# A change to a kernel

A Trainium2 kernel in raw Bass. Each change is traced through the code before it is run; then its result is given, and at the end why.

## The inputs

From the reference program:

~~~python
D_MODEL = 1024
BATCH = 1
SEQ = 256
DEPTH = 2
MEM_LEN = 256
CONV_DIM = 512
CONV_WIDTH = 3
MLA_HEADS = 8
QK_NOPE_DIM = 64
QK_ROPE_DIM = 32
V_HEAD_DIM = 64
Q_RANK = 384
KV_RANK = 256
ROPE_BASE = 10000.0
Q_BLOCK = 128
XATTN_HEADS = 4
XATTN_HEAD_DIM = D_MODEL // XATTN_HEADS
N_EXPERTS = 64
TOP_K = 8
N_GROUPS = 8
TOPK_GROUPS = 4
EXPERT_DIM = 256
SHARED_DIM = 256
ROUTE_SCALE = 2.5
LN_EPS = 1e-5
RMS_EPS = 1e-6
DEEPNORM_ALPHA = (2 * DEPTH) ** 0.25
DEEPNORM_BETA = (8 * DEPTH) ** -0.25
IN_SPLIT_SIZES = (CONV_DIM, CONV_DIM, CONV_DIM, Q_RANK, KV_RANK, QK_ROPE_DIM, D_MODEL, D_MODEL)
IN_DIM = 3 * CONV_DIM + Q_RANK + KV_RANK + QK_ROPE_DIM + 2 * D_MODEL
kernel_name = 'hybrid_conv_mla_memxattn_moe_deepnorm'
~~~

The reference program's inputs, by name, type and shape:

~~~text
x: float32 [1, 256, 1024]
mem: float32 [1, 256, 1024]
positions: int32 [1, 256]
w_in: float32 [2, 1024, 4256]
w_conv: float32 [2, 3, 1, 512]
w_conv_out: float32 [2, 512, 1024]
q_norm: float32 [2, 384]
w_uq: float32 [2, 384, 768]
kv_norm: float32 [2, 256]
w_uk: float32 [2, 256, 512]
w_uv: float32 [2, 256, 512]
w_attn_out: float32 [2, 512, 1024]
w_mix_out: float32 [2, 1024, 1024]
ln1_g: float32 [2, 1024]
ln1_b: float32 [2, 1024]
w_xq: float32 [2, 1024, 1024]
w_xk: float32 [2, 1024, 1024]
w_xv: float32 [2, 1024, 1024]
w_xo: float32 [2, 1024, 1024]
ln2_g: float32 [2, 1024]
ln2_b: float32 [2, 1024]
w_router: float32 [2, 1024, 64]
router_bias: float32 [2, 64]
w_gate: float32 [2, 64, 1024, 256]
w_up: float32 [2, 64, 1024, 256]
w_down: float32 [2, 64, 256, 1024]
ws_gate: float32 [2, 1024, 256]
ws_up: float32 [2, 1024, 256]
ws_down: float32 [2, 256, 1024]
ln3_g: float32 [2, 1024]
ln3_b: float32 [2, 1024]
~~~

## The kernel

This version passes the check below. Parts that the changes do not touch are left out, as marked.

~~~python
from contextlib import ExitStack
import numpy as np
import concourse.bass as bass
from concourse import mybir
ALU = mybir.AluOpType
ACT = mybir.ActivationFunctionType
AX_X = mybir.AxisListType.X
F32 = mybir.dt.float32
F32R = mybir.dt.float32r
I32 = mybir.dt.int32
P = 128
D_MODEL = 1024
SEQ = 256
DEPTH = 2
MEM_LEN = 256
CONV_DIM = 512
CONV_WIDTH = 3
HEADS = 8
NOPE = 64
ROPE = 32
HALF_ROPE = ROPE // 2
QK = NOPE + ROPE
V_DIM = 64
# ... lines 24 to 27 left out
X_DIM = D_MODEL // X_HEADS
EXPERTS = 64
TOP_K = 8
GROUPS = 8
TOP_GROUPS = 4
EXPERT_DIM = 256
ROUTE_SCALE = 2.5
LN_EPS = 1e-5
RMS_EPS = 1e-6
ALPHA = (2 * DEPTH) ** 0.25
MLA_SCALE = QK ** -0.5
X_SCALE = X_DIM ** -0.5
TT = SEQ // P
KC = D_MODEL // P
# ... lines 42 to 53 stand in the diff
TAKEN = 3e30
IN_B, IN_C, IN_H = 0, CONV_DIM, 2 * CONV_DIM
# ... lines 56 to 65 left out
WORK = 4
# ... lines 67 to 72 left out
BANK_USES = [len(range(b, n_jobs, WORK)) for b in range(WORK)]
def job(stage, i=0):
    assert i < JOBS[stage]
    n = FIRST_JOB[stage] + i
    return n % WORK, SETUP_USES + n // WORK + 1
LOADS = ["cq", "ckv_uv", "c", "h", "b", "uq_uk", "ga0", "ga1", "gb0", "gb1", "conv_out", "attn_out",
         "mix0", "mix1", "xk0", "xk1", "xq0", "xq1", "xv0", "xv1", "xo0", "xo1", "shared", "down_router"]
DENSE_USES = len(LOADS) // RING
# ... lines 81 to 85 left out
PAR_BIAS = PAR_LN + 6 * KC
# ... lines 87 to 89 left out
def build_trunk(nc, x, mem, positions, w_in, w_conv, w_conv_out, q_norm, w_uq, kv_norm, w_uk, w_uv,
                w_attn_out, w_mix_out, ln1_g, ln1_b, w_xq, w_xk, w_xv, w_xo, ln2_g, ln2_b,
                w_router, router_bias, w_gate, w_up, w_down, ws_gate, ws_up, ws_down, ln3_g, ln3_b, out):
    with ExitStack() as ctx:
        def sb(name, shape, dt=F32):
            return ctx.enter_context(nc.sbuf_tensor(name, shape, dt))
# ... lines 96 to 110 stand in the diff
        cos = sb("cos", [P, TT, HALF_ROPE])
        sin = sb("sin", [P, TT, HALF_ROPE])
        small = sb("small", [P, 96])
        rounds = sb("rounds", [1, DEPTH], I32)
        bodies = sb("bodies", [1, DEPTH + 1], I32)
# ... lines 116 to 121 left out
        moments = small[:, 54:58]
        ln_rstd = small[:, 90:92]
        ln_shift = small[:, 92:94]
# ... lines 125 to 127 left out
        gate_sum = sb("gate_sum", [P, TT])
        busiest = sb("busiest", [P, 4])
        bodies_f = sb("bodies_f", [1, 2])
        penalty = sb("penalty", [P, TT * GROUPS])
# ... lines 132 to 146 stand in the diff
            n = int(np.prod(shape))
            v = arena[:, at:at + n]
            if len(shape) == 2:
                return v.rearrange("p (a b) -> p a b", a=shape[0])
            if len(shape) == 3:
                return v.rearrange("p (a b c) -> p a b c", a=shape[0], b=shape[1])
            return v
        K = 1024
        gb = view(0, 2, D_MODEL)
        XN = view(16 * K, TT, D_MODEL)
# ... lines 157 to 168 left out
        S = view(6 * K, HEADS, 3 * P)
# ... lines 170 to 183 left out
        centred = view(2 * K, TT, D_MODEL)
        sharedT = view(2 * K, 2, SEQ)
        shared_act = view(2 * K + 512, 2, SEQ)
# ... lines 187 to 193 left out
        cmp_a = view(3 * K + 896, TT * GROUPS, GROUPS)
# ... lines 195 to 205 stand in the diff
        moe_sum = [ctx.enter_context(nc.psum_tensor(f"moe_sum{b}", [P, BANK], F32)) for b in range(4)]
# ... lines 207 to 209 left out
        small_loaded = sem("small_loaded")
# ... lines 211 to 221 stand in the diff
        dve_order = sem("dve_order")
# ... lines 223 to 233 left out
        moments_ready = sem("moments_ready")
        ln_rstd_ready = sem("ln_rstd_ready")
        ln_shift_ready = sem("ln_shift_ready")
        norm_ready = [sem("norm_ready_0"), sem("norm_ready_1")]
        ln_loaded = sem("ln_loaded")
        ln_applied = sem("ln_applied")
        layer_done = sem("layer_done")
        xmax_ready = sem("xmax_ready")
        xprobs_ready = sem("xprobs_ready")
        chosen_ready = sem("chosen_ready")
# ... lines 244 to 247 left out
        gate_up_done = sem("gate_up_done")
        silu_ready = sem("silu_ready")
        hid_ready = sem("hid_ready")
        gated_filled = sem("gated_filled")
        gated_ready = sem("gated_ready")
        selT_ready = sem("selT_ready")
        slot_gate_ready = sem("slot_gate_ready")
# ... lines 255 to 257 left out
        gather_ready = [sem("gather_ready_a"), sem("gather_ready_b")]
        down_filled = [sem("down_filled_0"), sem("down_filled_1")]
# ... lines 260 to 264 left out
        def alone(eng, s, value):
            eng.wait_ge(s, value)
            eng.sem_inc(passed, 1)
        def ordered(eng, s):
            n, last = [0], [None]
            def step(ins):
                n[0] += 1
                last[0] = (s, n[0])
                return ins.then_inc(s, 1)
            def tell(ins, semaphore, value):
                last[0] = (semaphore, value)
                return ins.then_inc(semaphore, 1)
            def take(ins, l, stage, i=0):
                b, k = job(stage, i)
                return tell(ins, taken[b], l * BANK_USES[b] + k)
            def settle():
                if last[0]:
                    eng.wait_ge(*last[0])
# ... lines 283 to 288 left out
        def wait_filled(eng, l, stage, i=0):
            b, n = job(stage, i)
            eng.wait_ge(filled[b], l * BANK_USES[b] + n)
            return work[b]
        def wait_taken(eng, l, stage, count=None, first=0):
# ... lines 294 to 297 left out
            for b, n in last.items():
                eng.wait_ge(taken[b], l * BANK_USES[b] + n)
        def chunks(slot, k, n, at=0):
# ... lines 301 to 306 stand in the diff
        @block.sync
        def _(sp):
            x2, m2 = x.rearrange("o s d -> (o s) d"), mem.rearrange("o s d -> (o s) d")
            sp.dma_start(mem_sb, m2.rearrange("(t p) d -> p t d", p=P)).then_inc(mem_loaded, 16)
            sp.dma_start(X[:, :, :], x2.rearrange("(t p) d -> p t d", p=P)).then_inc(x_loaded, 16)
            sp.wait_ge(small_loaded, SMALL_LOADS * 16)
            sp.wait_ge(consts_ready, 1)
# ... lines 314 to 360 left out
            def wait_read(l, n):
                if LOADS[n] == "down_router":
                    alone(sp, shared_down, l + 1)
                else:
                    b, k = job(*last_job[LOADS[n]])
                    alone(sp, filled[b], l * BANK_USES[b] + k)
            def load_ln(l, g, b, which):
                sp.wait_ge(ln_applied, l * 3 + which + 1)
                for j, w in ((0, g), (1, b)):
                    sp.dma_start(gb[:, j, :], w[bass.ds(l, 1)].rearrange("o d -> (o d)").partition_broadcast(P)
                                 ).then_inc(ln_loaded, 16)
# ... lines 372 to 384 stand in the diff
                        load_ln(l, ln1_g, ln1_b, 0)
# ... lines 386 to 439 stand in the diff
            sp.dma_start(out_tiles[:, 0, :], X[:, 0, :]).then_inc(out_stored, 16)
            sp.wait_ge(ln_applied, 3 * DEPTH + 1)
            sp.dma_start(out_tiles[:, 1, :], X[:, 1, :]).then_inc(out_stored, 16)
            sp.wait_ge(out_stored, 32)
        @block.gpsimd
        def _(pool):
            step, tell, take, settle, restart = ordered(pool, pool_order)
# ... lines 447 to 453 stand in the diff
            for i in range(HALF_ROPE):
                f = float(np.float32(ROPE_BASE) ** np.float32(-i / HALF_ROPE))
                step(pool.memset(inv_freq[:, i:i + 1], f))
# ... lines 457 to 472 stand in the diff
            pool.dma_start(par_all[:, :, PAR_BIAS:], router_bias.partition_broadcast(P)).then_inc(norm_loaded, 16)
            restart()
            pool.sem_inc(ln_applied, 1)
            def inverse_root(dst, src, eps, ready):
                step(pool.tensor_scalar(dst, src, eps, None, ALU.add))
                settle()
                pool.tensor_tensor(dst, dst, minus_half[:, :], ALU.pow).then_inc(ready, 1)
            with pool.Fori(0, DEPTH) as l:
# ... lines 481 to 490 stand in the diff
                        settle()
                        pool.tensor_scalar(ln_shift[:, t:t + 1], ln_shift[:, t:t + 1], -1.0, None, ALU.mult
# ... lines 493 to 495 left out
                    for half in range(2):
                        pool.wait_ge(norm_ready[half], l * 6 + 2 * which + 4)
                    pool.wait_ge(ln_loaded, (l * 3 + which + 1) * 32)
# ... lines 499 to 514 left out
        def _(pe):
# ... lines 516 to 538 left out
            def accumulate(dst, pairs, l=None, arriving=None):
                for k, (a, b) in enumerate(pairs):
                    if arriving and k % 2 == 0:
                        bank, n = job(arriving, k // 2)
                        if n > seen.get(bank, -1):
                            pe.wait_ge(taken[bank], l * BANK_USES[bank] + n)
# ... lines 545 to 552 stand in the diff
                for c in range(2):
# ... lines 554 to 556 left out
                mm.then_inc(filled[b], 1)
# ... lines 558 to 585 left out
            with pe.Fori(0, DEPTH) as l:
# ... lines 587 to 747 left out
                for b in range(WORK):
                    last = SETUP_USES + max(n for n in range(n_jobs) if n % WORK == b) // WORK + 1
                    if last > seen.get(b, -1):
# ... lines 751 to 756 stand in the diff
                    if c >= 2:
                        pe.wait_ge(gather_ready[c % 2], before * (KC // 2) + c // 2)
                    gather(c, (3, 1)[c % 2])
                    if c == 1:
# ... lines 761 to 766 stand in the diff
                            rows = slice(q * SLOTS, (q + 1) * SLOTS)
                            mm = pe.matmul(moe_sum[2 * (q % TT) + half][:, :], selT[rows, b, k, :],
# ... lines 769 to 771 left out
                def scatter_straight(b, k, pairs):
                    for half in range(2):
                        pe.wait_ge(hi_ready[half], pairs)
                        pe.wait_ge(lo_ready[half], pairs)
                    scatter(b, k, ((0, 0), (1, 0), (2, 1), (3, 1))).then_inc(straight_done, 1)
                def scatter_crossed(b, k, pairs):
# ... lines 778 to 807 stand in the diff
                            scatter_straight((b - (k == 0)) % 2, (k - 1) % BATCH, pairs + q)
                        if k == 0:
                            pe.wait_ge(sel_ready, batch + (b + 2))
                        pe.wait_ge(gather_ready[1], (batch + (b + 1)) * (KC // 2) + k)
                        gather(2 * k, 3)
                        pe.wait_ge(hid_ready, pairs + (q + 1))
                        for c in range(2):
                            mm = pe.transpose(work[0][:, c * P:(c + 1) * P], hid[:, c * P:(c + 1) * P], ident[:, :])
                        mm.then_inc(hidT_filled, 1)
# ... lines 817 to 830 stand in the diff
                            pe.wait_ge(sel_gate_ready, batch + (b + 2))
# ... lines 832 to 837 stand in the diff
                with pe.Fori(0, more) as r:
# ... lines 839 to 849 left out
        def _(act):
# ... lines 851 to 863 left out
            def norm_transposed(l, stage, which):
                for i in (0, 2):
                    w = wait_filled(act, l, stage, i)
                    for c in range(2):
                        k = PAR_LN + 2 * which * KC + 2 * i + c
                        ins = act.activation(XT[:, 2 * i + c, :], w[:, c * SEQ:(c + 1) * SEQ], ACT.Identity,
                                             scale=par[:, k:k + 1], bias=par[:, k + KC:k + KC + 1])
                        if c == 0:
                            step(ins)
                    take(ins, l, stage, i)
# ... lines 874 to 880 stand in the diff
            with act.Fori(0, DEPTH) as l:
                base = act.value_load(bodies[0:1, bass.ds(l, 1)], min_val=0, max_val=4 * BODIES * DEPTH)
# ... lines 883 to 968 left out
                w = wait_filled(act, l, "shared", 0)
                take(act.activation(shared_act, w[:, :].rearrange("p (m t) -> p m t", m=2), ACT.Silu),
                     l, "shared", 0)
                act.wait_ge(ln_applied, l * 3 + 3)
                for t in range(TT):
# ... lines 974 to 1000 stand in the diff
                                take_gated(batch + (b + 2))
# ... lines 1002 to 1006 left out
        def _(dve):
            step, tell, take, settle, restart = ordered(dve, dve_order)
            def then(ins):
                step(ins)
                settle()
            for b in range(WORK):
# ... lines 1013 to 1018 stand in the diff
            for t in range(TT):
                for half in range(2):
                    cols = slice(half * BANK, (half + 1) * BANK)
                    dve.tensor_copy(XN[:, t, cols], X[:, t, cols]).then_inc(norm_ready[half], 1)
            dve.wait_ge(small_loaded, SMALL_LOADS * 16)
            dve.wait_ge(consts_ready, 2)
# ... lines 1025 to 1043 left out
            def add_and_normalize(l, stage, which):
                dve.wait_ge(ln_applied, l * 3 + which + 1)
# ... lines 1046 to 1081 stand in the diff
                                                      scalar=ln_rstd[:, t:t + 1], in1=gb[:, 1, :],
                                                      op0=ALU.mult, op1=ALU.add),
                             (layer_done if t == 0 else ln_applied), (l + 1 if t == 0 else l * 3 + 4))
            def norm_transposed(l, stage, which):
                for i in (1, 3):
                    w = wait_filled(dve, l, stage, i)
                    for c in range(2):
                        k = PAR_LN + 2 * which * KC + 2 * i + c
                        ins = dve.tensor_scalar(XT[:, 2 * i + c, :], w[:, c * SEQ:(c + 1) * SEQ],
# ... lines 1091 to 1095 left out
            with dve.Fori(0, DEPTH) as l:
# ... lines 1097 to 1167 left out
                    take(dve.tensor_copy(kT[0:QK, 4 * g:4 * g + 4, t * P:(t + 1) * P],
                                         w[0:QK, :].rearrange("p (h t) -> p h t", h=4)), l, "qkT", i)
# ... lines 1170 to 1179 stand in the diff
                    step(dve.tensor_reduce(row_max[:, hs, 1], S[:, hs, P:3 * P], AX_X, ALU.max))
# ... lines 1181 to 1271 left out
                tell(dve.tensor_scalar(chosen, marked, TAKEN, None, ALU.is_equal), chosen_ready, l + 1)
# ... lines 1273 to 1284 stand in the diff
                                       gate_sum[:, :].unsqueeze(2).to_broadcast([P, TT, EXPERTS]), ALU.mult))
# ... lines 1286 to 1308 left out
                def build_gated(first, count):
                    dve.wait_ge(sel_ready, count)
                    dve.tensor_tensor(
                        sel_gate[:, :, :, :, :].rearrange("p k e t s -> p (k e t) s"),
                        sel[:, :, :, :, :].rearrange("p k e t s -> p (k e t) s").bitcast(F32),
                        gates[:, first, :].rearrange("p e t -> p (e t)").unsqueeze(2).to_broadcast([P, 2 * BATCH * TT, SLOTS]),
# ... lines 1315 to 1325 stand in the diff
                build_gated(slice(0, 2 * BATCH), before + 1)
# ... lines 1327 to 1332 left out
                with dve.Fori(0, more) as r:
                    with dve.Fori(0, BODIES) as i:
                        pairs = dve.snap((base + r * BODIES + i) * BODY_PAIRS)
                        batch = dve.snap((base + r * BODIES + i) * 2 + l)
                        for q in range(BODY_PAIRS):
                            b, k = q // BATCH, q % BATCH
                            upcoming = bass.ds(i * (4 * BATCH) + (b + 1) * 2 * BATCH, 2 * BATCH)
                            if k == 0:
                                dve.wait_ge(gather_filled[1], (batch + (b + 1)) * (KC // 2))
# ... lines 1342 to 1348 stand in the diff
                            dve.tensor_copy(hidT, work[0][:, 0:2 * P].rearrange("p (c s) -> p c s", c=2)
# ... lines 1350 to 1352 left out
                            for half in range(2):
                                cols = slice(half * BANK, (half + 1) * BANK)
                                dve.wait_ge(hi_ready[half], pairs + (q + 1))
# ... lines 1356 to 1387 left out
~~~

## The check

Each version is built for the chip and then run in the instruction-level simulator with its race detector on. The run must end, and the outputs must be finite and agree with the reference within bounds. A version can fail by a data race, a semaphore race, a deadlock, NaN or inf, wrong values, a read of memory that it has not written, or a refusal by the build. The simulator fills memory that was never written with NaN and refuses most reads of bytes that still belong to an earlier tile.

## Change 1, to the kernel above

~~~diff
--- before.py
+++ after.py
@@ -42,12 +42,13 @@
 BANK = 512
 SLOT = KC * BANK
 RING = 6
+UNITS = 8
 SLOTS = 32
 PAIRS = EXPERTS // 2
 BATCH = 4
 BODY_PAIRS = 2 * BATCH
 BODIES = PAIRS // BODY_PAIRS
-RING_USES = BODY_PAIRS // 2
+RING_USES = 3 * BODY_PAIRS // UNITS
 PADDED = EXPERTS + 2 * BATCH
 MASKED = -1e30
 FAR = 1e4
@@ -96,15 +97,15 @@
         def sem(name):
             return ctx.enter_context(nc.semaphore(name))
         ring = sb("ring", [P, RING, SLOT])
-        X = sb("X", [P, TT, D_MODEL])
         memT = sb("memT", [P, KC, MEM_LEN])
         pos = sb("pos", [P, PADDED, TT])
         gates = sb("gates", [P, PADDED, TT])
-        gated = sb("gated", [P, BATCH, P])
+        hidden = sb("hidden", [P, 2 * EXPERT_DIM])
+        xg_more = sb("xg_more", [P, KC // 2, BATCH * P])
         slot_gate = sb("slot_gate", [P, 2, BATCH])
         ident = sb("ident", [P, P])
         earlier = sb("earlier", [P, P])
-        mask = sb("mask", [P, 3 * P])
+        ident_r = sb("ident_r", [P, P], F32R)
         iota = sb("iota", [P, SLOTS])
         par_all = sb("par_all", [P, DEPTH, N_PAR])
         par = sb("par", [P, N_PAR])
@@ -132,15 +133,15 @@
         stats = sb("stats", [P, TT, 12])
         minus_half = sb("minus_half", [P, 1])
         inv_freq = sb("inv_freq", [P, HALF_ROPE])
-        with nc.sbuf_tensor("XT", [P, KC, SEQ], F32) as XT, nc.sbuf_tensor("arena", [P, 18 * 1024], F32) as arena:
+        with (nc.sbuf_tensor("X", [P, TT, D_MODEL], F32) as X, nc.sbuf_tensor("XT", [P, KC, SEQ], F32) as XT,
+              nc.sbuf_tensor("arena", [P, 18 * 1024], F32) as arena):
             pass
+        out_hi = sb("out_hi", [P, D_MODEL], F32R)
+        out_lo = sb("out_lo", [P, D_MODEL], F32R)
         sel = sb("sel", [P, BATCH, 2, TT, SLOTS], F32R)
         sel_gate = sb("sel_gate", [P, BATCH, 2, TT, SLOTS])
         selT = sb("selT", [P, 2, BATCH, P], F32R)
-        sb("below_out", [P, 10 * 1024])
-        out_hi = sb("out_hi", [P, D_MODEL], F32R)
-        out_lo = sb("out_lo", [P, D_MODEL], F32R)
-        sb("below_x", [P, 2 * 1024])
+        sb("below_x", [P, 14 * 1024])
         x_lo = sb("x_lo", [P, TT, D_MODEL], F32R)
         x_hi = sb("x_hi", [P, TT, D_MODEL], F32R)
         def view(at, *shape):
@@ -195,11 +196,15 @@
         cmp_b = view(4 * K, TT * GROUPS, GROUPS)
         before_group = view(4 * K + 128, GROUPS, GROUPS)
         ones = view(4 * K + 256, P)
-        xg = [view(2 * K + b * 4 * K, KC, BATCH * P) for b in range(2)]
-        ahead = view(6 * K, 2, SLOT)
-        act_gate = view(12 * K, EXPERT_DIM)
-        hid = view(12 * K + 256, EXPERT_DIM)
-        hidT = view(12 * K + 512, 2, P)
+        xg_first, xg_second = view(2 * K, KC, BATCH * P), view(0, KC // 2, BATCH * P)
+        xg = [[xg_first[:, c, :] for c in range(KC)],
+              [(xg_second if c < KC // 2 else xg_more)[:, c % (KC // 2), :] for c in range(KC)]]
+        ahead = view(6 * K, UNITS - RING, SLOT)
+        unit = [ring[:, u, :] if u < RING else ahead[:, u - RING, :] for u in range(UNITS)]
+        hid = hidden[:, 0:EXPERT_DIM]
+        hidT = hidden[:, EXPERT_DIM:].rearrange("p (c s) -> p c s", c=2)
+        gated = hidden[:, :].rearrange("p (k t) -> p k t", k=BATCH)
+        mask = view(0, 3 * P)
         mem_sb = view(0, TT, D_MODEL)
         ang = view(2 * K, 8, TT * HALF_ROPE)
         work = [ctx.enter_context(nc.psum_tensor(f"work{b}", [P, BANK], F32)) for b in range(WORK)]
@@ -211,11 +216,12 @@
         norm_loaded = sem("norm_loaded")
         ident_ready = sem("ident_ready")
         consts_ready = sem("consts_ready")
+        ident_r_ready = sem("ident_r_ready")
+        mask_ready = sem("mask_ready")
         angles_ready = sem("angles_ready")
         sines_ready = sem("sines_ready")
         rope_ready = sem("rope_ready")
-        slot_loaded = [sem(f"slot_loaded{s}") for s in range(RING)]
-        ahead_loaded = sem("ahead_loaded")
+        slot_loaded = [sem(f"slot_loaded{s}") for s in range(UNITS)]
         filled = [sem(f"filled{b}") for b in range(WORK)]
         taken = [sem(f"taken{b}") for b in range(WORK)]
         act_order = sem("act_order")
@@ -301,6 +307,8 @@
             return ring[:, slot, at:at + k * n].rearrange("p (k n) -> p k n", k=k)
         def in_chunks(x, t):
             return x[:, t, :].rearrange("p (q c) -> p c q", c=KC)
+        def in_rows(x, t):
+            return x[:, t, :].rearrange("p (c q) -> p q c", c=KC)
         def by_chunk(x, t):
             return x[:, t, :].rearrange("p (c q) -> p c q", c=KC)
         block = ctx.enter_context(nc.Block())
@@ -372,13 +380,19 @@
             e_gate = w_gate.rearrange("l e (p k) f -> (l e) p k f", k=KC)
             e_up = w_up.rearrange("l e (p k) f -> (l e) p k f", k=KC)
             e_down = w_down.rearrange("l e (k p) d -> (l e) p k d", p=P)
+            def wait_unit_read(m, pairs, halves):
+                q, part = divmod(m - UNITS, 3)
+                if part == 2:
+                    alone(sp, down_filled[1], pairs + (q + 1))
+                else:
+                    alone(sp, gate_up_done, halves + (2 * q + part + 1))
             more, start = sp.alloc_register("sp_rounds"), sp.alloc_register("sp_start")
             with sp.Fori(0, DEPTH) as l:
                 base = sp.value_load(bodies[0:1, bass.ds(l, 1)], min_val=0, max_val=4 * BODIES * DEPTH)
                 for n, name in enumerate(LOADS):
                     s = n % RING
                     if n < RING:
-                        alone(sp, down_filled[1] if s % 3 == 2 else gate_up_done, base * BODY_PAIRS + (1 + s // 3))
+                        wait_unit_read(UNITS * RING_USES + s, base * BODY_PAIRS, base * (2 * BODY_PAIRS))
                     else:
                         wait_read(l, n - RING)
                     if name == "xq1":
@@ -386,54 +400,49 @@
                     for dst, src in sources(name, l, s):
                         sp.dma_start(dst, src).then_inc(slot_loaded[s], 16)
                 load_ln(l, ln2_g, ln2_b, 1)
-                def load_gate_up(dst, expert, loaded):
-                    at = bass.ds(expert, 1)
-                    for h, w in enumerate((e_gate, e_up)):
-                        sp.dma_start(dst[:, h * SLOT // 2:(h + 1) * SLOT // 2].rearrange("p (k n) -> p k n", k=KC),
-                                     w[at].rearrange("o p k f -> (o p) k f")).then_inc(loaded, 16)
-                def load_down(s, pair_first):
-                    for e in range(2):
-                        sp.dma_start(chunks(s, 2, D_MODEL, e * SLOT // 2),
-                                     e_down[bass.ds(pair_first + e, 1)].rearrange("o p k d -> (o p) k d")
-                                     ).then_inc(slot_loaded[s], 16)
-                first = sp.snap(l * EXPERTS)
-                for e in range(2):
-                    wait_read(l, len(LOADS) - RING + e)
-                    sp.sem_inc(slot_loaded[e], 32)
-                    load_gate_up(ring[:, e, :], first + (4 + e), slot_loaded[e])
+                def load_unit(m, pair_first):
+                    u, part = m % UNITS, m % 3
+                    for i in range(2):
+                        if part == 2:
+                            dst = unit[u][:, i * SLOT // 2:(i + 1) * SLOT // 2].rearrange("p (k n) -> p k n", k=2)
+                            src = e_down[bass.ds(pair_first + i, 1)].rearrange("o p k d -> (o p) k d")
+                        else:
+                            dst = unit[u].rearrange("p (w e k n) -> p w e k n", w=2, e=2, k=KC // 2)[:, i]
+                            src = (e_gate, e_up)[i][bass.ds(pair_first, 2), :, part * (KC // 2):(part + 1) * (KC // 2), :
+                                                    ].rearrange("e p k f -> p e (k f)")
+                            dst = dst.rearrange("p e k n -> p e (k n)")
+                        sp.dma_start(dst, src).then_inc(slot_loaded[u], 16)
+                first = [sp.snap(l * EXPERTS + 2 * q) for q in range(BODY_PAIRS)]
+                for m in (0, 1):
+                    wait_read(l, len(LOADS) - RING + m)
+                    load_unit(m, first[0])
                 b, n = job("xpT", JOBS["xpT"] - 1)
                 alone(sp, filled[b], l * BANK_USES[b] + n)
-                load_gate_up(ahead[:, 0, :], first, ahead_loaded)
-                wait_read(l, len(LOADS) - RING + 2)
-                load_down(2, first)
-                wait_read(l, len(LOADS) - RING + 3)
-                load_gate_up(ahead[:, 1, :], first + 1, ahead_loaded)
-                load_gate_up(ring[:, 3, :], first + 2, slot_loaded[3])
-                wait_read(l, len(LOADS) - RING + 4)
-                load_gate_up(ring[:, 4, :], first + 3, slot_loaded[4])
-                wait_read(l, len(LOADS) - RING + 5)
-                load_down(5, first + 2)
-                def load_pair(l, i, j, pairs, gate_up=True):
-                    pair_first = sp.snap(l * EXPERTS + i * 4 + 2 * j)
-                    for e in range(2):
-                        if gate_up:
-                            sp.wait_ge(gate_up_done, pairs + (j + 1))
-                            load_gate_up(ring[:, 3 * j + e, :], pair_first + e, slot_loaded[3 * j + e])
-                    sp.wait_ge(down_filled[1], pairs + (j + 1))
-                    load_down(3 * j + 2, pair_first)
-                pairs = sp.snap(base * BODY_PAIRS + 2)
-                load_pair(l, 1, 0, pairs, gate_up=False)
-                load_pair(l, 1, 1, pairs)
+                load_unit(6, first[2])
+                for m in (2, 3):
+                    wait_read(l, len(LOADS) - RING + m)
+                    load_unit(m, first[m // 3])
+                load_unit(7, first[2])
+                for m in (4, 5):
+                    wait_read(l, len(LOADS) - RING + m)
+                    load_unit(m, first[m // 3])
+                def load_body(body, pair_firsts, units):
+                    pairs, halves = sp.snap((body + 1) * BODY_PAIRS), sp.snap((body + 1) * (2 * BODY_PAIRS))
+                    for m in units:
+                        wait_unit_read(m, pairs, halves)
+                        load_unit(m, pair_firsts[m // 3])
+                load_body(base, first, range(UNITS, UNITS * RING_USES))
                 sp.reg_mov(more, 1)
-                sp.reg_mov(start, 2)
+                sp.reg_mov(start, 1)
                 with sp.Fori(0, more) as r:
-                    with sp.Fori(start, PAIRS // 2) as i:
-                        pairs = sp.snap((base + r * BODIES) * BODY_PAIRS + i * 2)
-                        for j in range(2):
-                            load_pair(l, i, j, pairs)
+                    with sp.Fori(start, BODIES) as i:
+                        firsts = [sp.snap(l * EXPERTS + i * (2 * BODY_PAIRS) + 2 * q) for q in range(BODY_PAIRS)]
+                        load_body(sp.snap(base + r * BODIES + i), firsts, range(UNITS * RING_USES))
                     sp.reg_mov(start, 0)
                     alone(sp, routing_ready, l + 1)
                     sp.reg_load(more, rounds[0:1, bass.ds(l, 1)])
+                done = sp.value_load(bodies[0:1, bass.ds(l + 1, 1)], min_val=0, max_val=4 * BODIES * DEPTH)
+                alone(sp, gate_up_done, sp.snap((done + 1) * (2 * BODY_PAIRS)))
                 load_ln(l, ln3_g, ln3_b, 2)
             out_tiles = out.rearrange("o (t p) d -> p (o t) d", p=P)
             sp.wait_ge(layer_done, DEPTH)
@@ -447,7 +456,6 @@
             tell(pool.memset(bodies[:, :], 0), consts_ready, 1)
             step(pool.memset(ident[:, :], 0.0))
             step(pool.memset(earlier[:, :], 0.0))
-            step(pool.memset(mask[:, :], 0.0))
             step(pool.memset(minus_half[:, :], -0.5))
             step(pool.iota(iota[:, :], pattern=[[1, SLOTS]], base=0, channel_multiplier=0,
                            allow_small_or_imprecise_dtypes=True))
@@ -457,16 +465,8 @@
             settle()
             tell(pool.affine_select(out=ident[:, :], in_=ident[:, :], compare_op=ALU.not_equal, fill=1.0,
                                     base=0, pattern=[[-1, P]], channel_multiplier=1), ident_ready, 1)
-            step(pool.affine_select(out=earlier[:, :], in_=earlier[:, :], compare_op=ALU.is_ge, fill=1.0,
-                                    base=0, pattern=[[-1, P]], channel_multiplier=1))
-            for c in (0, 2):
-                m = mask[:, c * P:(c + 1) * P]
-                ins = pool.affine_select(out=m, in_=m, compare_op=ALU.is_ge, fill=MASKED,
-                                         base=0, pattern=[[-1, P]], channel_multiplier=1)
-                if c == 0:
-                    step(ins)
-                else:
-                    tell(ins, consts_ready, 2)
+            tell(pool.affine_select(out=earlier[:, :], in_=earlier[:, :], compare_op=ALU.is_ge, fill=1.0,
+                                    base=0, pattern=[[-1, P]], channel_multiplier=1), consts_ready, 2)
             for j, w in enumerate((ln1_g, ln1_b, ln2_g, ln2_b, ln3_g, ln3_b)):
                 pool.dma_start(par_all[:, :, PAR_LN + j * KC:PAR_LN + (j + 1) * KC],
                                w.rearrange("l (p k) -> p l k", k=KC)).then_inc(norm_loaded, 16)
@@ -481,10 +481,24 @@
                 for i in range(4):
                     alone(pool, squares_ready, l * 4 + (i + 1))
                     inverse_root(rstd[:, i:i + 1], sumsq[:, i:i + 1], RMS_EPS, rstd_ready)
+                for i in range(2):
+                    b, n = job("rankT", i)
+                    alone(pool, filled[b], l * BANK_USES[b] + n)
+                step(pool.memset(mask, 0.0))
+                settle()
+                for c in (0, 2):
+                    m = mask[:, c * P:(c + 1) * P]
+                    ins = pool.affine_select(out=m, in_=m, compare_op=ALU.is_ge, fill=MASKED,
+                                             base=0, pattern=[[-1, P]], channel_multiplier=1)
+                    if c == 0:
+                        step(ins)
+                    else:
+                        ins.then_inc(mask_ready, 1)
                 for which in range(3):
                     for t in range(TT):
                         alone(pool, moments_ready, l * 6 + (2 * which + t + 1))
-                        inverse_root(ln_rstd[:, t:t + 1], moments[:, 2 * t + 1:2 * t + 2], LN_EPS, ln_rstd_ready)
+                        inverse_root(ln_rstd[:, t:t + 1], moments[:, 2 * t + 1:2 * t + 2],
+                                     LN_EPS / ALPHA ** 2 if which == 2 else LN_EPS, ln_rstd_ready)
                         alone(pool, ln_rstd_ready, l * 6 + (2 * which + t + 1))
                         step(pool.tensor_tensor(ln_shift[:, t:t + 1], moments[:, 2 * t:2 * t + 1],
                                                 ln_rstd[:, t:t + 1], ALU.mult))
@@ -545,8 +559,8 @@
                             seen[bank] = n
                     mm = pe.matmul(dst, a, b, start=(k == 0), stop=(k == len(pairs) - 1))
                 return mm
-            pe.sem_inc(gate_up_done, 2)
-            pe.sem_inc(down_filled[1], 2)
+            pe.sem_inc(gate_up_done, 2 * BODY_PAIRS)
+            pe.sem_inc(down_filled[1], BODY_PAIRS)
             pe.wait_ge(ident_ready, 1)
             pe.wait_ge(mem_loaded, 16)
             for b in range(WORK):
@@ -751,6 +765,7 @@
                         pe.wait_ge(taken[b], l * BANK_USES[b] + last)
                         seen[b] = last
                 before = pe.snap(base * 2 + l)
+                pe.wait_ge(ident_r_ready, 1)
                 pe.wait_ge(x_split_ready, l * TT + TT)
                 pe.wait_ge(sel_ready, before + 1)
                 for c in range(KC):
@@ -761,6 +776,12 @@
                         pe.wait_ge(sel_gate_ready, before + 1)
                         transpose_gated()
                 pe.wait_ge(gated_ready, before + 1)
+                def add_input(i):
+                    t, half = i // 2, i % 2
+                    for part in (x_hi, x_lo):
+                        rows = in_rows(part, t)[:, half * (BANK // KC):(half + 1) * (BANK // KC), :]
+                        pe.matmul(moe_sum[i][:, :].rearrange("p (q c) -> p q c", c=KC), ident_r[:, :], rows,
+                                  start=False, stop=False, skip_group_check=True)
                 def scatter(b, k, order):
                     for part in (out_hi, out_lo):
                         for q, half in order:
@@ -778,30 +799,28 @@
                     pe.wait_ge(straight_done, pairs)
                     scatter(b, k, ((2, 0), (3, 0), (0, 1), (1, 1))).then_inc(scattered, 1)
                 def expert_body(body, first=False):
-                    loaded = pe.snap((body * RING_USES + (l + 1) * DENSE_USES) * 32)
+                    loaded = [pe.snap((body * RING_USES + (l + 1) * DENSE_USES) * 32), pe.snap(body * (RING_USES * 32))]
                     pairs = pe.snap(body * BODY_PAIRS)
                     batch = pe.snap(body * 2 + l)
                     for q in range(BODY_PAIRS):
-                        b, k, slot = q // BATCH, q % BATCH, 3 * (q % 2)
-                        arrived = 32 * (q // 2 + 1)
-                        if first and q == 0:
-                            pe.wait_ge(ahead_loaded, l * 64 + 64)
-                        else:
-                            for e in range(2):
-                                pe.wait_ge(slot_loaded[slot + e], loaded + arrived)
+                        b, k = q // BATCH, q % BATCH
+                        def wait_unit(m):
+                            u = m % UNITS
+                            pe.wait_ge(slot_loaded[u], loaded[u // RING] + 32 * (m // UNITS + 1))
+                            return unit[u]
                         if k == 3:
                             pe.wait_ge(gated_ready, batch + (b + 2))
-                        for c in range(KC):
-                            if k == 0:
-                                pe.wait_ge(gather_ready[c % 2], (batch + b) * (KC // 2) + (c // 2 + 1))
-                            for e in range(2):
-                                src = ahead if first and q == 0 else ring[:, slot:slot + 2, :]
-                                wgu = src[:, e, :].rearrange("p (w k n) -> p w k n", w=2, k=KC)
-                                rows = slice(e * TT * SLOTS, (e + 1) * TT * SLOTS)
-                                mm = pe.matmul(work[0][rows, :],
-                                               xg[b][:, c, k * P + e * TT * SLOTS:k * P + (e + 1) * TT * SLOTS],
-                                               wgu[:, :, c, :], start=(c == 0), stop=(c == KC - 1))
-                        mm.then_inc(gate_up_done, 1)
+                        for part in range(2):
+                            wgu = wait_unit(3 * q + part).rearrange("p (w e k n) -> p w e k n", w=2, e=2, k=KC // 2)
+                            for c in range(part * (KC // 2), (part + 1) * (KC // 2)):
+                                if k == 0:
+                                    pe.wait_ge(gather_ready[c % 2], (batch + b) * (KC // 2) + (c // 2 + 1))
+                                for e in range(2):
+                                    rows = slice(e * TT * SLOTS, (e + 1) * TT * SLOTS)
+                                    mm = pe.matmul(work[0][rows, :],
+                                                   xg[b][c][:, k * P + e * TT * SLOTS:k * P + (e + 1) * TT * SLOTS],
+                                                   wgu[:, :, e, c % (KC // 2), :], start=(c == 0), stop=(c == KC - 1))
+                            mm.then_inc(gate_up_done, 1)
                         if not (first and q == 0):
                             if k == 1:
                                 pe.wait_ge(selT_ready, batch + (b + 1))
@@ -817,14 +836,14 @@
                         if not (first and q == 0):
                             scatter_crossed((b - (k == 0)) % 2, (k - 1) % BATCH, pairs + q)
                         pe.wait_ge(hidT_ready, pairs + (q + 1))
-                        pe.wait_ge(slot_loaded[slot + 2], loaded + arrived)
+                        wd_unit = wait_unit(3 * q + 2)
                         for half in range(2):
                             w = work[1 + half]
                             for c in range(2):
                                 for e in range(2):
                                     rows = slice(e * TT * SLOTS, (e + 1) * TT * SLOTS)
-                                    wd = chunks(slot + 2, 2, D_MODEL, e * SLOT // 2)
-                                    mm = pe.matmul(w[rows, :], hidT[:, c, rows], wd[:, c, half * BANK:(half + 1) * BANK],
+                                    wd = wd_unit.rearrange("p (e k n) -> p e k n", e=2, k=2)
+                                    mm = pe.matmul(w[rows, :], hidT[:, c, rows], wd[:, e, c, half * BANK:(half + 1) * BANK],
                                                    start=(c == 0), stop=(c == 1))
                             mm.then_inc(down_filled[half], 1)
                         if k == 2:
@@ -832,6 +851,8 @@
                             transpose_gated()
                         pe.wait_ge(gather_ready[0], (batch + (b + 1)) * (KC // 2) + (k + 1))
                         gather(2 * k + 1, 3)
+                        if first and q >= BODY_PAIRS - 4:
+                            add_input(q - (BODY_PAIRS - 4))
                 expert_body(base, first=True)
                 pe.reg_mov(more, 1)
                 pe.reg_mov(start, 1)
@@ -874,7 +895,8 @@
             def normalize(l, which):
                 for t in range(TT):
                     act.wait_ge(ln_shift_ready, l * 6 + (2 * which + t + 1))
-                    act.activation(XN[:, t, 0:BANK], X[:, t, 0:BANK], ACT.Identity, scale=ln_rstd[:, t:t + 1],
+                    src = moe_sum[2 * t][:, :] if which == 2 else X[:, t, 0:BANK]
+                    act.activation(XN[:, t, 0:BANK], src, ACT.Identity, scale=ln_rstd[:, t:t + 1],
                                    bias=ln_shift[:, t:t + 1]).then_inc(norm_ready[0], 1)
             more = act.alloc_register("act_rounds")
             act.wait_ge(consts_ready, 1)
@@ -974,27 +996,33 @@
                     act.copy(by_chunk(x_hi, t), in_chunks(X, t)).then_inc(x_hi_ready, 1)
                 def take_gather(b, c, bank, count):
                     act.wait_ge(gather_filled[0], count)
-                    act.copy(xg[b][:, c, :], work[bank][:, :]).then_inc(gather_ready[0], 1)
+                    act.copy(xg[b][c], work[bank][:, :]).then_inc(gather_ready[0], 1)
                 def take_gated(count):
                     act.wait_ge(gated_filled, count)
-                    act.copy(gated[:, :, :], work[0][:, :].rearrange("p (k t) -> p k t", k=BATCH)).then_inc(gated_ready, 1)
+                    act.copy(gated, work[0][:, :].rearrange("p (k t) -> p k t", k=BATCH)).then_inc(gated_ready, 1)
                 before = act.snap(base * 2 + l)
                 for c in range(0, KC, 2):
                     take_gather(0, c, 3, before * (KC // 2) + (c // 2 + 1))
                     if c == 0:
                         take_gated(before + 1)
+                act.wait_ge(selT_ready, before + 1)
+                act.wait_ge(slot_gate_ready, before + 1)
                 act.reg_mov(more, 1)
                 with act.Fori(0, more) as r:
                     with act.Fori(0, BODIES) as i:
                         pairs = act.snap((base + r * BODIES + i) * BODY_PAIRS)
+                        halves = act.snap((base + r * BODIES + i) * (2 * BODY_PAIRS))
                         batch = act.snap((base + r * BODIES + i) * 2 + l)
                         for q in range(BODY_PAIRS):
                             b, k = q // BATCH, q % BATCH
-                            act.wait_ge(gate_up_done, pairs + (q + 3))
-                            act.activation(act_gate, work[0][:, 0:EXPERT_DIM], ACT.Silu).then_inc(silu_ready, 1)
+                            act.wait_ge(gate_up_done, halves + 2 * (BODY_PAIRS + q + 1))
+                            if k == 3:
+                                act.wait_ge(selT_ready, batch + (b + 2))
+                                act.wait_ge(slot_gate_ready, batch + (b + 2))
+                            act.activation(hid, work[0][:, 0:EXPERT_DIM], ACT.Silu).then_inc(silu_ready, 1)
                             take_gather(1 - b, 2 * k, 3, (batch + (b + 1)) * (KC // 2) + (k + 1))
                             for half in range(2):
-                                act.wait_ge(down_filled[half], pairs + (q + 1 + 2 * half))
+                                act.wait_ge(down_filled[half], pairs + (q + 1 + BODY_PAIRS * half))
                                 act.copy(out_hi[:, half * BANK:(half + 1) * BANK], work[1 + half][:, :]
                                          ).then_inc(hi_ready[half], 1)
                             if k == 2:
@@ -1013,6 +1041,8 @@
                 dve.wait_ge(filled[b], 1)
                 dve.tensor_copy(memT[:, 2 * b:2 * b + 2, :], work[b][:, :].rearrange("p (c t) -> p c t", c=2)
                                 ).then_inc(taken[b], 1)
+            dve.wait_ge(ident_ready, 1)
+            dve.tensor_copy(ident_r[:, :], ident[:, :]).then_inc(ident_r_ready, 1)
             step(dve.memset(par[:, PAR_LN + 4 * KC:PAR_LN + 5 * KC], 1.0))
             step(dve.memset(par[:, PAR_LN + 5 * KC:PAR_LN + 6 * KC], 0.0))
             dve.wait_ge(x_loaded, 16)
@@ -1046,36 +1076,37 @@
                 for i in range(4):
                     t, half = (i % 2, i // 2) if stage else (i // 2, i % 2)
                     cols = slice(half * BANK, (half + 1) * BANK)
-                    w = wait_filled(dve, l, stage, i) if stage else moe_sum[2 * t + half]
-                    ins = dve.scalar_tensor_tensor(out=X[:, t, cols], in0=X[:, t, cols], scalar=ALPHA, in1=w[:, :],
-                                                   op0=ALU.mult, op1=ALU.add)
                     if stage:
-                        take(ins, l, stage, i)
-                    else:
-                        step(ins)
-                    settle()
-                    step(dve.bn_stats(stats[:, t, 6 * half:6 * half + 6], X[:, t, cols]))
+                        w = wait_filled(dve, l, stage, i)
+                        take(dve.scalar_tensor_tensor(out=X[:, t, cols], in0=X[:, t, cols], scalar=ALPHA, in1=w[:, :],
+                                                      op0=ALU.mult, op1=ALU.add), l, stage, i)
+                        settle()
+                    step(dve.bn_stats(stats[:, t, 6 * half:6 * half + 6],
+                                      X[:, t, cols] if stage else moe_sum[2 * t + half][:, :]))
                     if half == 1:
                         settle()
                         tell(dve.bn_aggr(moments[:, 2 * t:2 * t + 2], stats[:, t, :]), moments_ready,
                              l * 6 + (2 * which + t + 1))
                 def centre(t):
-                    return dve.scalar_tensor_tensor(out=centred[:, t, :], in0=X[:, t, :],
-                                                    scalar=moments[:, 2 * t:2 * t + 1], in1=gb[:, 0, :],
-                                                    op0=ALU.subtract, op1=ALU.mult)
+                    for half in range(2):
+                        cols = slice(half * BANK, (half + 1) * BANK)
+                        step(dve.scalar_tensor_tensor(out=centred[:, t, cols], in0=moe_sum[2 * t + half][:, :],
+                                                      scalar=moments[:, 2 * t:2 * t + 1], in1=gb[:, 0, cols],
+                                                      op0=ALU.subtract, op1=ALU.mult))
                 if which == 2:
                     dve.wait_ge(ln_loaded, (l * 3 + 3) * 32)
                     settle()
-                    step(centre(0))
+                    centre(0)
                 for t in range(TT):
                     dve.wait_ge(ln_rstd_ready, l * 6 + (2 * which + t + 1))
-                    tell(dve.tensor_scalar(XN[:, t, BANK:], X[:, t, BANK:], moments[:, 2 * t:2 * t + 1],
+                    src = moe_sum[2 * t + 1][:, :] if which == 2 else X[:, t, BANK:]
+                    tell(dve.tensor_scalar(XN[:, t, BANK:], src, moments[:, 2 * t:2 * t + 1],
                                            ln_rstd[:, t:t + 1], ALU.subtract, ALU.mult),
                          norm_ready[1], l * 6 + (2 * which + t + 3))
                 if which == 2:
                     for t in range(TT):
                         if t == 1:
-                            step(centre(1))
+                            centre(1)
                         dve.wait_ge(norm_ready[0], l * 6 + (t + 7))
                         settle()
                         tell(dve.scalar_tensor_tensor(out=X[:, t, :], in0=centred[:, t, :],
@@ -1170,10 +1201,11 @@
                 wait_taken(dve, l, "xT0")
                 dve.wait_ge(norm_loaded, NORM_LOADS * 16)
                 step(dve.tensor_copy(par[:, PAR_LN:], par_all[:, bass.ds(l, 1), PAR_LN:].rearrange("p o n -> p (o n)")))
+                dve.wait_ge(mask_ready, l + 1)
                 def maxima(g):
                     for h in range(4 * g, 4 * g + 4):
                         w = wait_filled(dve, l, "scores", h)
-                        take(dve.tensor_tensor(S[:, h, :], w[:, 0:3 * P], mask[:, :], ALU.add), l, "scores", h)
+                        take(dve.tensor_tensor(S[:, h, :], w[:, 0:3 * P], mask, ALU.add), l, "scores", h)
                     settle()
                     hs = slice(4 * g, 4 * g + 4)
                     step(dve.tensor_reduce(row_max[:, hs, 0], S[:, hs, 0:P], AX_X, ALU.max))
@@ -1273,12 +1305,13 @@
                 settle()
                 wait_taken(dve, l, "shared", 1)
                 w = wait_filled(dve, l, "shared", 1)
-                take(dve.tensor_tensor(sharedT, shared_act, w[:, :].rearrange("p (m t) -> p m t", m=2), ALU.mult),
-                     l, "shared", 1)
+                take(dve.scalar_tensor_tensor(out=sharedT, in0=shared_act, scalar=1.0 / ALPHA,
+                                              in1=w[:, :].rearrange("p (m t) -> p m t", m=2),
+                                              op0=ALU.mult, op1=ALU.mult), l, "shared", 1)
                 then(dve.tensor_tensor(weight, score, chosen, ALU.mult))
                 then(dve.tensor_reduce(gate_sum[:, :], weight, AX_X, ALU.add))
                 then(dve.reciprocal(gate_sum[:, :], gate_sum[:, :]))
-                then(dve.tensor_scalar(gate_sum[:, :], gate_sum[:, :], ROUTE_SCALE, None, ALU.mult))
+                then(dve.tensor_scalar(gate_sum[:, :], gate_sum[:, :], ROUTE_SCALE / ALPHA, None, ALU.mult))
                 gates_t = gates[:, :, :].rearrange("p e t -> p t e")
                 pos_t = pos[:, :, :].rearrange("p e t -> p t e")
                 then(dve.tensor_tensor(gates_t[:, :, 0:EXPERTS], weight,
@@ -1315,11 +1348,11 @@
                         ALU.mult).then_inc(sel_gate_ready, 1)
                 def take_gated(b, count):
                     dve.wait_ge(gated_ready, count)
-                    dve.tensor_scalar(selT[:, b, :, :], gated[:, :, :], 0.0, None, ALU.is_gt).then_inc(selT_ready, 1)
-                    dve.tensor_reduce(slot_gate[:, b, :], gated[:, :, :], AX_X, ALU.add).then_inc(slot_gate_ready, 1)
+                    dve.tensor_scalar(selT[:, b, :, :], gated, 0.0, None, ALU.is_gt).then_inc(selT_ready, 1)
+                    dve.tensor_reduce(slot_gate[:, b, :], gated, AX_X, ALU.add).then_inc(slot_gate_ready, 1)
                 def take_gather(b, c, bank, count):
                     dve.wait_ge(gather_filled[1], count)
-                    dve.tensor_copy(xg[b][:, c, :], work[bank][:, :]).then_inc(gather_ready[1], 1)
+                    dve.tensor_copy(xg[b][c], work[bank][:, :]).then_inc(gather_ready[1], 1)
                 settle()
                 before = dve.snap(base * 2 + l)
                 build_sel(slice(0, 2 * BATCH))
@@ -1342,7 +1375,7 @@
                                 build_sel(upcoming)
                                 dve.wait_ge(slot_gate_ready, batch + (b + 1))
                             dve.wait_ge(silu_ready, pairs + (q + 1))
-                            dve.scalar_tensor_tensor(out=hid, in0=act_gate, scalar=slot_gate[:, b, k:k + 1],
+                            dve.scalar_tensor_tensor(out=hid, in0=hid, scalar=slot_gate[:, b, k:k + 1],
                                                      in1=work[0][:, EXPERT_DIM:2 * EXPERT_DIM],
                                                      op0=ALU.mult, op1=ALU.mult).then_inc(hid_ready, 1)
                             dve.wait_ge(hidT_filled, pairs + (q + 1))
~~~

### Trace

1. The diff in order.
   - Constants: UNITS = 8, and RING_USES goes from 4 to 3.
   - SBUF: `X` joins the released group with `XT` and `arena`. `out_hi`/`out_lo` move to its head. `hidden`, `xg_more` and `ident_r` are new; `gated` and `mask` lose their own space.
   - Views: `xg[1]` is split over arena 0..2K and `xg_more`; `unit[6..7]` = `ahead`; `hid`, `hidT` and `gated` share `hidden`; `mask` is at arena 0.
   - Semaphores: `ident_r_ready`, `mask_ready` and two more `slot_loaded` arrive; `ahead_loaded` goes.
   - SP: expert loads go by unit, and the LN3 load waits for the last gate/up.
   - Pool: mask built per layer, eps/ALPHA² for LN3.
   - PE: gate/up in two parts, `add_input` into `moe_sum`.
   - ACT: silu into `hid`, extra waits, LN3 reads `moe_sum`.
   - DVE: `ident_r`, LN3 statistics and `centre` from `moe_sum`, 1/ALPHA scales, wait for `mask_ready`.

2. Addresses, in words from the head of the released group.
   - Underneath: X 0..2048, XT 2048..4096, arena 4096..22528.
   - On top: `out_hi` 0..1024, `out_lo` ..2048, `sel` ..2560, `sel_gate` ..3072, `selT` ..4096, `below_x` ..18432, `x_lo` ..20480, `x_hi` ..22528.
   - So `x_lo` is arena 14K..16K and `x_hi` 16K..18K, as before. `ahead` takes 6K..14K and `xg_first` 2K..6K, so these do not meet.
   - Growth is 1792 words, 7 KiB; the total cannot be formed from the printed lines.

3. Does `out_hi` destroy X while it is needed? ACT writes `out_hi` after `down_filled`. The PE reaches that only after `pe.wait_ge(x_split_ready, l * TT + TT)`, so X has been split. LN3 no longer reads X, and `X[:, t, :]` is rewritten from `centred`. This closes.

4. Unit counts.
   - A body has 24 units, three uses for each of 8 slots.
   - m=8: divmod(0,3) gives q=0, part 0, so the wait is for halves+1, after unit 0's part 0.
   - m=0 of a later body: divmod(-8,3) gives (-3,1), so the wait is halves-4. The previous body's unit 16 is q=5 part 1, count 12 of 16, and 16-12=4 agrees.
   - m=23: divmod(15,3) gives (5,0), halves+11, which is unit 15.
   - Dense slot s=0 passes m=24, giving (5,1), base*16+12. With base=0 the initial 16 satisfies it.
   - The PE waits for 32*(m//8+1) plus body*96, plus the dense uses for slots 0..5. Units 6 and 7 use `loaded[1]`, without dense uses. All agree.

5. Load shapes. A gate/up destination is [p,2,4*256], its source `"e p k f -> p e (k f)"`; one part carries four of the eight k. PE reads `wgu[:, :, e, c % 4, :]`, which is gate and up, 512 columns, one bank. Down is laid out `(e k n)` on both sides. These agree.

6. Is arena 0..2K safe as half of `xg[1]`?
   - The LN2 use of `gb` ends before `ln_applied` 3l+3, which ACT awaits before splitting X; the gathers follow the split.
   - The LN3 load waits for gate_up_done = (done+1)*16, the final part of the final body, the last reader of `xg[1]`. The late gathers of the last body target `xg[0]`.
   - `done` is loaded after `routing_ready`, the same ordering that next layer's `base` load had. Which line writes `bodies[l+1]` is left out.

7. Mask. Pool memsets, settles, selects twice and increments `mask_ready` once per layer; DVE waits for l+1. `load_ln(l, ln1_g, ln1_b, 0)` comes at "xq1", after the read of LOADS[11] = "attn_out", which depends on the masked scores. What else lies at arena 0 up to rankT is left out. The printed order is consistent.

8. `hidden`. `gated` covers `hid` and `hidT`. At k=2 the PE runs the down matmuls before `transpose_gated()`, so ACT's copy follows the reads of `hidT`. At k=3 ACT waits for selT_ready and slot_gate_ready at batch+b+2 before silu overwrites `gated`. The first body is covered by the waits at before+1. In-place `hid` on DVE is read after `silu_ready`. This closes.

9. `add_input`. `x_hi` is stored (c q); `in_rows` gives q, c; half 0 takes q 0..63, which are X columns 0..511. The output is [128,64,8] = 512 fp32, one bank. `ident_r` is written by DVE as F32R and awaited. Only the first body, q=4..7, calls it with i=0..3, so X is added once, as hi plus lo. start=False adds to the open sum.

10. Scale. Gates and shared act carry 1/ALPHA, so `moe_sum` = X + m/ALPHA; its variance is smaller by ALPHA² and eps is divided likewise. The normalised value is unchanged.

11. LN3 readers of PSUM. Before, DVE alone read `moe_sum` and ACT read X from SBUF. Now ACT runs `src = moe_sum[2 * t][:, :]` after only `act.wait_ge(ln_shift_ready, l * 6 + (2 * which + t + 1))`. DVE reads the same banks in `bn_stats` and in `centre`, `in0=moe_sum[2 * t + half][:, :]`. Is every pair on one bank ordered?
    - t=0, `bn_stats`: banks 0 and 1 are read, then `moments_ready`, Pool's rstd and shift, then ACT. Ordered.
    - t=0, `centre(0)`: DVE gives moments_ready for t=0, does bn_stats on banks 2 and 3 and bn_aggr, waits for `ln_loaded`, settles on its own count, and reads moe_sum[0]. ACT is released to read moe_sum[0] by Pool's shift. DVE has waited for neither `ln_shift_ready` nor `norm_ready[0]`, and nothing makes ACT wait for `centre(0)`. Unordered.
    - t=1: `centre(1)` reads moe_sum[2] after the wait for norm_ready[0] at 6l+7, which is ACT's t=0 copy only. The wait for 6l+8 comes after `centre(1)`. ACT's t=1 read of moe_sum[2] is unordered with it.
    - The XN halves on DVE read banks 1 and 3, which ACT does not touch.

12. Do two reads count? The Trainium skill's page on PSUM says that ScalarE and VectorE reading one bank × quadrant together raises PSUM_COLLISION, and colliding readers mostly get wrong data. Both accesses cover all 128 partitions. In the expert loop the two engines are kept apart: `silu_ready` before DVE reads work[0], `hi_ready` before it takes the low part. LN3 lacks such a wait. DVE has two bn_stats of 512 elements between the release and `centre(0)`, Pool a short chain of small ops, so an overlap is plausible but not forced. An order-based detector needs no overlap.

13. Weighing. Counts, aliases, scales and unit reuse close. The one open item is the unordered ACT/DVE pair on moe_sum[0], met first at the end of layer 0, and again on moe_sum[2]. No value is corrupted by software order alone, so a checker that ignores read against read would pass the kernel. Under the stated bank rule the forecast is a PSUM bank conflict.

Verdict before the run: it fails with a data race (chance of passing: 42 in 100).

### Result

The version failed with a data race.

~~~text
PsumBankConflict: PSUM bank conflict (core 0): Activation READ(moe_sum0) and the earlier DVE READ(moe_sum0) both use PSUM bank 4, partitions 0-31, and nothing orders them: the earlier instruction is DVE instruction #432 and engine Activation is only synchronized with DVE instructions through #428.
Prior Instruction I-5032 : DVE TensorScalarPtr wait:S[moments_ready]>=R[DVE_tmp_5029] out=[dt.float32@arena_set+2048:[[18432, 128], [1, 512]]] in=[dt.float32@moe_sum0_set:[[512, 128], [1, 512]], dt.float32@small_set+54:[[96, 128], [1, 1]], dt.float32@arena_set:[[18432, 128], [1, 512]]] op0=AluOpType.subtract reverse0=False op1=AluOpType.mult reverse1=False apply_transpose=False is_tensor_scalar_addr=False is_scalar_tensor_tensor=True is_tensor_tensor_scan=False negate_second_output=False  update:S[dve_order]++1
Current Instruction I-4195 : ACT Activation wait:S[ln_shift_ready]>=R[Activation_tmp_4192] out=[dt.float32@arena_set+16384:[[18432, 128], [1, 512]]] in=[dt.float32@moe_sum0_set:[[512, 128], [1, 512]], dt.float32@small_set+92:[[96, 128], [1, 1]], dt.float32@small_set+90:[[96, 128], [1, 1]], 0] func=ActivationFunctionType.Identity  update:S[norm_ready_0]++1
~~~

## Trying a fix

Step 11 found it. The DVE line I-5032 reads moe_sum0 into arena+2048, which is `centre(0)`; the ACT line I-4195 reads moe_sum0 for `XN[:, 0, 0:BANK]`. DVE #429 to #432, after the synchronized #428, fit two `bn_stats`, one `bn_aggr` and `centre(0)`. `centre(1)` needs the same wait.

~~~diff
--- before.py
+++ after.py
@@ -1089,4 +1089,5 @@
                              l * 6 + (2 * which + t + 1))
                 def centre(t):
+                    dve.wait_ge(norm_ready[0], l * 6 + (t + 7))
                     for half in range(2):
                         cols = slice(half * BANK, (half + 1) * BANK)
~~~

DVE starts each `centre(t)` only after ACT's read of `moe_sum[2 * t]`: setup gives 2, earlier LNs 4, so the count is 6l+t+7. ACT needs only Pool's shift, whose moments DVE has already sent before `centre(0)`, so no cycle arises. The wait takes no space. The remaining risk is a later fault hidden behind this stop, in layer 1, its reused arena bytes or the final values. Chance of passing: 84 in 100.

The patched version passed the check.

The run confirms that holding `centre(t)` behind ACT's read settles both pairs, banks moe_sum[0] and moe_sum[2], in both layers. The patched version was not run on a chip.

The patch cures the fault. DVE gives up the overlap of `centre(t)` with Pool's chain and ACT's read. The second half, on `moe_sum[2 * t + 1]`, waits too, although ACT never reads that bank. The later wait on `norm_ready[0]` at `l * 6 + (t + 7)` is now redundant.

## Why change 1 failed

The deciding rule is that two engines' accesses to one PSUM bank and partition group need an order, two reads included; it is in the message and agrees with the Trainium skill's PSUM page. Before the change ACT took its half of LN3 from X in SBUF, so DVE alone read these banks there. A chip would be exposed too: if the reads overlap, the page reports the error status and mostly wrong data. Whether they overlap was not run.

The trace in hindsight. Step 11 decided it: it names the unordered pairs at t=0 and t=1 and the wait missing on each side. Step 12 supplies the bank rule.

The result settles step 13's doubt whether the checker counts read against read: it does. The failing run stopped before the pair on moe_sum[2]; in the patched version both pairs are ordered by the one wait inside `centre`. Steps 6 and 7 lean partly on left-out lines, namely the writer of `bodies[l+1]` and what else lies at arena 0; the patched version passed with those parts unchanged.

To carry over. When a change moves an engine's operand from SBUF to PSUM, check that engine's accesses against every other engine's accesses to the same bank and 32-partition quadrant. Each such pair needs an order between its two instructions, two reads included.
